# A change to a kernel

A Trainium2 kernel in raw Bass. Each change is traced through the code before it is run; then its result is given, and at the end why.

## The inputs

From the reference program:

~~~python
D_MODEL = 1024
BATCH = 1
SEQ = 256
DEPTH = 1
N_MEM = 256
SB_HEADS = 8
SB_HEAD_DIM = 64
SB_WIDTH = SB_HEADS * SB_HEAD_DIM
ML_HEADS = 4
ML_HEAD_DIM = 128
ML_WIDTH = ML_HEADS * ML_HEAD_DIM
ML_CONV = 4
ML_CHUNK = 128
XA_HEADS = 4
XA_HEAD_DIM = 128
XA_WIDTH = XA_HEADS * XA_HEAD_DIM
N_BRANCH = 3
D_FF = 2816
FF_CONV = 3
Q_BLOCK = 128
EPS = 1e-6
IN_SIZES = (SB_WIDTH, SB_WIDTH, SB_WIDTH, ML_WIDTH, ML_WIDTH, ML_WIDTH, ML_WIDTH,
            ML_HEADS, ML_HEADS, XA_WIDTH, N_BRANCH * D_MODEL)
IN_TOTAL = sum(IN_SIZES)
DEPTH_2 = 2
MEM_LEN = 256
HG_HEADS = 8
HG_KDIM = 128
HG_VDIM = 128
HG_QK_W = HG_HEADS * HG_KDIM
HG_WIDTH = HG_HEADS * HG_VDIM
HG_CHUNK = 64
MLA_HEADS = 8
MLA_NOPE = 64
MLA_ROPE = 32
MLA_VDIM = 64
MLA_WIDTH = MLA_HEADS * MLA_VDIM
MLA_Q_RANK = 256
MLA_KV_RANK = 128
ROPE_THETA = 10000.0
MEM_HEADS = 4
MEM_HDIM = 128
MEM_WIDTH = MEM_HEADS * MEM_HDIM
MIX_WIDTH = HG_WIDTH + MLA_WIDTH + MEM_WIDTH
IN_WIDTH = sum(IN_SIZES_2)
RMS_EPS = 1e-6
def setup_inputs(seed=0):
    out = dict(first_inputs(seed))
    for name, value in second_inputs(seed + 1).items():
        if name != "x":
            out[name + "_2"] = value
    return out
def setup_inputs(seed=0):
    import zlib
    import numpy as np
    out = dict(_drawn_inputs(seed))
    spreads = {}
    factors = {'g_mix': 3.499,
     'ml_conv_b': 8.0,
     'ml_b_i': 64.0,
     'ml_g_out': 8.0,
     'g_mem': 8.0,
     'xa_g_q': 8.0,
     'xa_g_k': 8.0,
     'g_ffn': 3.784,
     'ff_conv_b': 7.596,
     'mem_2': 6.149,
     'hgrn_lb_logits_2': 4.042,
     'hgrn_out_norm_2': 8.0,
     'mla_q_norm_2': 8.0,
     'mla_kv_norm_2': 8.0,
     'w_mla_uq_2': 4.52,
     'w_mla_uk_2': 5.019,
     'w_mla_uv_2': 2.892,
     'w_mem_k_2': 6.875,
     'w_mem_v_2': 5.94}
    for name, (base, spread) in spreads.items():
        noise = np.random.default_rng([zlib.crc32(name.encode()), seed]).standard_normal(out[name].shape)
        drawn = base * np.exp(spread * noise) if base else spread * noise
        out[name] = __import__('jax').numpy.asarray(drawn.astype(out[name].dtype))
    for name, factor in factors.items():
        out[name] = (out[name] * factor).astype(out[name].dtype)
    return out
~~~

## The kernel

This version passes the check below. Parts that the changes do not touch are left out, as marked.

~~~python
import contextlib
import math
import numpy as np
import concourse.bass as bass
from concourse import mybir
F32 = mybir.dt.float32
F32R = mybir.dt.float32r
U32 = mybir.dt.uint32
I32 = mybir.dt.int32
ALU = mybir.AluOpType
ACT = mybir.ActivationFunctionType
AX = mybir.AxisListType
P = 128
SEQ, DM = 256, 1024
NB = SEQ // P
KT = DM // P
EPS, LN_EPS, NEG = 1e-6, 1e-5, -1e30
LAYERS = 2
# ... lines 19 to 23 left out
FT = D_FF // P
# ... lines 25 to 29 left out
HALVES = (64, 32, 16, 8, 4, 2, 1)
SMALL = HALVES[2:]
def constants():
# ... lines 33 to 56 left out
    at, n = {}, 0
    for name, a in parts.items():
        at[name] = (n, n + a.shape[1])
# ... lines 60 to 75 left out
def piece_dims(loads):
    return loads[0][1], sum(n for _, _, n, _ in loads)
def wide(w, col, n=512, row=0, rows=DM):
    return [piece(w, r, 2, col, n) for r in range(row, row + rows, 2 * P)]
def block1_groups(a):
    w = a["w_in"][0]
    o = {}
    at = 0
# ... lines 84 to 105 left out
def layer_groups(a, L):
    w = a["w_in_2"][L]
    o = {}
    at = 0
# ... lines 110 to 130 left out
SLOTS = 4
class Signals:
    def __init__(self, new):
# ... lines 134 to 139 left out
        self.mem_in = new("mem_in")
        self.mem2_in = new("mem2_in")
        self.rows_in = new("rows_in")
        self.ln_in = new("ln_in")
        self.out_done = new("out_done")
# ... lines 145 to 147 left out
        self.mixed = new("mixed")
# ... lines 149 to 151 left out
        self.tree_ok = new("tree_ok")
        self.lb_a = new("lb_a")
# ... lines 154 to 159 stand in the diff
        self.tr_hi = new("tr_hi")
        self.xa_ss = new("xa_ss")
# ... lines 162 to 205 left out
        self.ff_l = new("ff_l")
# ... lines 207 to 245 left out
        self.ln_v = new("ln_v")
        self.ln_r = new("ln_r")
        self.eps_ok = new("eps_ok")
        self.merged = new("merged")
STAGES1, STAGES2 = 8, 6
# ... lines 251 to 254 left out
def stack_kernel(nc, a, out):
    groups = [((None, name), ps) for name, ps in block1_groups(a)]
    for L in range(LAYERS):
        groups += [((L, name), ps) for name, ps in layer_groups(a, L)]
    place, first, shape, pieces = {}, {}, {}, []
    for g, (key, ps) in enumerate(groups):
# ... lines 261 to 264 left out
    for c, loads in enumerate(pieces):
# ... lines 266 to 268 left out
    with ctx:
# ... lines 270 to 274 left out
        act_hi = sb("act_hi", [P, KT, SEQ], F32R)
        act_lo = sb("act_lo", [P, KT, SEQ], F32R)
        y_hi = sb("y_hi", [P, FT, SEQ], F32R)
        y_lo = sb("y_lo", [P, FT, SEQ], F32R)
        tree = sb("tree_r", [P, NB, 1 + len(HALVES), P], F32R)
        X = sb("X", [P, NB, DM])
        const = sb("const", [P, CONST.shape[1]])
        cols1 = sb("cols1", [P, 8, KT])
# ... lines 283 to 289 left out
        stat = sb("stat", [P, 256])
        epsb = sb("epsb", [P, 2])
        posi = sb("posi", [P, NB], I32)
        turns = sb("turns", [P, NB * ROPE // 2], I32)
        arena = sb("arena", [P, 16384])
# ... lines 295 to 312 left out
        def over(v, n):
            return v.unsqueeze(1).to_broadcast([v.shape[0], n, *v.shape[1:]])
# ... lines 315 to 321 left out
            def link(ins):
                count[0] += 1
                ins.then_inc(sem, 1)
                eng.wait_ge(sem, count[0])
            return link
        def done(name, L):
            return s.w_used, first[L, name] + len(shape[L, name])
        def out_of(name, L):
            g = place[L, name]
            return evac[g % 2], g // 2 + 1
        def bank(name, L=None):
            return proj[place[L, name] % 2][:, :, :]
        def tiles(name, L=None):
            return bank(name, L).rearrange("p b (j t) -> p (b j) t", t=SEQ)
        def stage(n, L):
            return s.mixed, n if L is None else STAGES1 + STAGES2 * L + n
        def pieces_until(name, L):
            return min(first[L, name] + len(shape[L, name]) + SLOTS, len(pieces))
        MEM = ar(4096, NB, DM)
        XN = ar(6144, NB, DM)
        QK, QKV = ar(0, 16, P), ar(2048, NB, 512)
# ... lines 343 to 370 left out
        LNG, LNB = ar(12288, DM), ar(13312, DM)
# ... lines 372 to 374 left out
        MEM_hi, MEM_lo = y_hi[:, 14:22, :], y_lo[:, 14:22, :]
        STG8, STG44, STG10, STG16 = arena[0:8, 0:1024], arena[0:44, 1024:1536], arena[0:10, 1536:1664], arena[0:16, 1664:1792]
        TREE_IN = ar(12288, 2048)
        def halves(mul, u, i):
            l = 4 * (u % 2) + i
            half = P if l == 0 else HALVES[l - 1]
            heads = slice(u // 2 * 2, u // 2 * 2 + 2)
            z, q, k = (x.rearrange("p h t -> p (h t)").rearrange("p (n s x) -> p n s x", s=2, x=half)
                       for x in (HZ[u % 2][:, i, :, :], HQT[:, heads, :], HKT[:, heads, :]))
            mul(z[:, :, 0, :], z[:, :, 0, :], k[:, :, 0, :], ALU.mult)
            return mul(z[:, :, 1, :], z[:, :, 1, :], q[:, :, 1, :], ALU.mult)
        block = ctx.enter_context(nc.Block())
# ... lines 387 to 403 stand in the diff
            pool.dma_start(gout[:, :], a["ml_g_out"].rearrange("l h d -> l (h d)").to_broadcast([P, 512])).then_inc(s.rows_in, 16)
# ... lines 405 to 409 left out
            for L in range(LAYERS):
                if L + 1 < LAYERS:
                    pool.wait_ge(*(stage(8, None) if L == 0 else stage(STAGES2, L - 1)))
# ... lines 413 to 421 left out
                pool.dma_start(LNG[:, :], a["ln_g_2"][L:L + 1, :].to_broadcast([P, DM])).then_inc(s.ln_in, 16)
                pool.dma_start(LNB[:, :], a["ln_b_2"][L:L + 1, :].to_broadcast([P, DM])).then_inc(s.ln_in, 16)
# ... lines 424 to 438 stand in the diff
                    if ready is not None:
                        ready(seen + k)
                    wh = whi[slot][:, 0:k * cols].rearrange("p (k c) -> p k c", c=cols)
                    wl = wlo[slot][:, 0:k * cols].rearrange("p (k c) -> p k c", c=cols)
                    last = None
                    if name.rstrip("0123456789") in FEATURE_MAJOR:
                        for j in range(cols // P):
                            o = o_feature[:, j, :]
                            for i in range(k):
                                begin, end = seen + i == 0, seen + i == total - 1
                                wc = slice(j * P, (j + 1) * P)
                                mm(o, wh[:, i, wc], hi[:, k0 + i, :], start=begin and j % 2 == 0, stop=False, skip_group_check=True)
                                mm(o, wh[:, i, wc], lo[:, k0 + i, :], start=False, stop=False, skip_group_check=True)
                                last = mm(o, wl[:, i, wc], hi[:, k0 + i, :], start=False, stop=end, skip_group_check=True)
                    else:
                        for b in range(NB):
                            o = o_token[:, b, 0:cols]
                            tb = slice(b * P, (b + 1) * P)
                            for i in range(k):
                                begin, end = seen + i == 0, seen + i == total - 1
# ... lines 459 to 464 stand in the diff
            def turn(n, src, tile0=0):
                for k in range(tile0, tile0 + n):
                    for b in range(NB):
                        last = nc.tensor.transpose(mix[:, k // 2, (k % 2) * SEQ + b * P:(k % 2) * SEQ + (b + 1) * P], src(k, b), ident)
                    if k % 2 or k == tile0 + n - 1:
                        last.then_inc(s.tr_done, 1)
# ... lines 471 to 500 left out
                nc.tensor.transpose(mix[:, 1, v * 44:(v + 1) * 44], STG44[:, v * P:(v + 1) * P], ident[0:44, 0:44])
# ... lines 502 to 512 stand in the diff
            project("xaq", None, act_hi, act_lo)
            project("sbq", None, act_hi, act_lo)
            pe.wait_ge(s.xa_n, 1)
            for j in range(8):
                for b in range(NB):
                    last = nc.tensor.transpose(mix[:, j // 2, (j % 2) * SEQ + b * P:(j % 2) * SEQ + (b + 1) * P], QK[:, (j // 4) * 8 + b * 4 + j % 4, :], ident)
# ... lines 519 to 526 left out
            pe.wait_ge(*out_of("sbv", None))
            for grp, more in enumerate((("mlq", "mlk"), ("mlv", "mlo"))):
                if grp:
                    pe.wait_ge(s.sb_yl, 1)
                else:
                    pe.wait_ge(*stage(4, None))
# ... lines 533 to 553 left out
            pe.wait_ge(*stage(5, None))
# ... lines 555 to 580 left out
            pe.wait_ge(*out_of("mlv", None))
# ... lines 582 to 592 left out
            pe.wait_ge(*stage(6, None))
# ... lines 594 to 599 left out
            for c in range(2):
                project(f"out1{c}", None, y_hi, y_lo, 8)
            pe.wait_ge(s.mem2_ok, 1)
            project("memk", None, MEM_hi, MEM_lo)
            pe.wait_ge(s.merged, 4)
            turn(KT, lambda k, b: MERGED[:, b, k * P:(k + 1) * P])
            pe.wait_ge(*stage(7, None))
# ... lines 607 to 631 stand in the diff
                pe.wait_ge(*out_of("memq", L))
                attend_scores(lambda h: MQT[:, h, :], lambda h: MKT[:, h, :])
                project("ckv", L, act_hi, act_lo)
                attend_turn(1 + L, MP)
                project("mlag", L, act_hi, act_lo)
                attend_values(1 + L, lambda m, h: MV[:, m, h * P:(h + 1) * P], MPT)
                pe.wait_ge(*stage(2, L))
# ... lines 639 to 643 left out
                pe.wait_ge(*stage(3, L))
# ... lines 645 to 703 left out
                def products(u):
# ... lines 705 to 709 left out
                    Z = HZ[u % 2]
                    for hd in range(2):
                        h = 2 * pair + hd
                        if four == 0:
                            z = Z[:, 0, hd, :]
                            last = mm(mix[:, 2, hd * P:(hd + 1) * P], z[:, 0:P], z[:, P:SEQ], start=True, stop=True)
                            for b in range(NB):
                                z = Z[:, 1, hd, b * P:(b + 1) * P]
                                at = SEQ + (2 * hd + b) * 64
                                mm(mix[0:64, 2, at:at + 64], z[:, 0:64], z[:, 64:P], start=True, stop=True)
                                z, at = Z[:, 2, hd, b * P:(b + 1) * P], (2 * hd + b) * 32
                                for n in range(2):
                                    mm(mix[64 * n:64 * n + 32, 3, at:at + 32], z[:, 64 * n:64 * n + 32], z[:, 64 * n + 32:64 * n + 64], start=True, stop=True)
                        for l in ((3,) if four == 0 else (4, 5, 6, 7, 8)):
                            zk, zq = (Z[:, l % 4, hd, :],) * 2 if l < 8 else (HKT[:, h, :], HQT[:, h, :])
                            at_bank, at = (3, P) if l == 3 else (2, (l - 4) * P) if l < 8 else (3, 0)
# ... lines 726 to 745 left out
                    pe.wait_ge(s.hg_sq, 4 * L + n + 1)
                    mm(mix[:, n, :], ones, HSQ[:, 2 * n:2 * n + 2, :], start=True, stop=True).then_inc(s.hg_ss, 1)
# ... lines 748 to 755 stand in the diff
                layer(L)
        @block.scalar
        def _(act):
            fn = nc.scalar.activation
            split = [0]
            def split_until(n):
                while split[0] < n:
                    c = split[0]
                    slot = c % SLOTS
                    act.wait_ge(w_loaded[slot], loaded[c])
                    if c >= SLOTS:
                        act.wait_ge(s.w_used, c - SLOTS + 1)
                    w = dims[c][0] * dims[c][1]
                    fn(whi[slot][:, 0:w], raw[slot][:, 0:w], ACT.Copy).then_inc(s.w_hi, 1)
                    split[0] += 1
            def leave(name, L, dst, func=ACT.Copy):
                split_until(pieces_until(name, L))
                act.wait_ge(*done(name, L))
                if name.rstrip("0123456789") in FEATURE_MAJOR:
                    src = tiles(name, L)
                else:
                    src = bank(name, L)[:, :, 0:piece_dims(shape[L, name][0])[1]]
                fn(dst, src, func).then_inc(out_of(name, L)[0], 1)
# ... lines 779 to 794 stand in the diff
            def attend_exp(i, PB, scale):
                for h in range(4):
                    act.wait_ge(s.at_m, 4 * i + h + 1)
                    for b in range(NB):
                        n = 2 * h + b
                        fn(PB[:, n, :], mix[:, h, b * SEQ:(b + 1) * SEQ], ACT.Exp, bias=stat[:, 80 + n:81 + n], scale=scale,
                           accum_out=stat[:, 88 + n:89 + n]).then_inc(s.at_e, 1)
            def attend_turned(i, PT):
                for h in range(4):
                    act.wait_ge(s.at_t, 4 * i + h + 1)
                    fn(PT[:, 2 * h:2 * h + 2, :], mix[:, h, :].rearrange("p (m t) -> p m t", m=2), ACT.Copy).then_inc(s.at_tk, 1)
            def attend_out(i, PB, y0, gated):
                for n in range(2):
                    if gated:
                        act.wait_ge(s.at_g, 2 * (i - 1) + n + 1)
                        src = PB[:, 2 * n:2 * n + 2, :]
                    else:
                        act.wait_ge(s.at_y, 2 * i + n + 1)
                        src = mix[:, n, :].rearrange("p (h t) -> p h t", h=2)
                    fn(y_hi[:, y0 + 2 * n:y0 + 2 * n + 2, :], src, ACT.Copy).then_inc(s.at_yh, 1)
            link = links(act, s.act_chain)
            act.dma_start(const[:, 0:P], a["const"][:, 0:P]).then_inc(s.ident_in, 16)
            for v, src in enumerate((a["g_mix"][0], a["g_mem"][0], a["g_ffn"][0])):
                act.dma_start(STG8[:, v * P:(v + 1) * P], src.rearrange("(j p) -> j p", p=P)).then_inc(s.params, 16)
# ... lines 819 to 825 left out
            act.dma_start(STG10[1:2, :], a["xa_g_k"]).then_inc(s.params, 16)
            act.dma_start(STG10[2:4, :], a["hgrn_out_norm_2"]).then_inc(s.params, 16)
# ... lines 828 to 848 stand in the diff
            LBX = stat[:, 96:112]
            link(fn(stat[:, 112:128], LBX, ACT.Abs))
            link(fn(stat[:, 112:128], stat[:, 112:128], ACT.Exp, scale=-1.0))
            fn(stat[:, 112:128], stat[:, 112:128], ACT.Ln, bias=1.0).then_inc(s.lb_b, 1)
# ... lines 853 to 856 left out
            rsqrt(stat[:, 16:32], stat[:, 0:16], XA_D, EPS, None).then_inc(s.xa_r, 1)
            leave("sbq", None, SBQK[:, 0:4, :])
            for j in range(8):
                if j % 2 == 0:
                    act.wait_ge(s.xa_t, j // 2 + 1)
                fn(QKT[:, j, :], mix[:, j // 2, (j % 2) * SEQ:(j % 2 + 1) * SEQ], ACT.Copy, scale=cols3[:, j // 4:j // 4 + 1]).then_inc(s.xa_tk, 1)
# ... lines 863 to 867 left out
            act.wait_ge(*stage(4, None))
            for grp in range(2):
# ... lines 870 to 873 left out
                fn(SBA, z, ACT.Abs, scale=SB_D ** -0.5).then_inc(s.sb_a, 1)
                act.wait_ge(s.sb_a, grp + 1)
                link(fn(SBA, SBA, ACT.Exp, scale=-1.0))
                fn(SBA, SBA, ACT.Ln, bias=1.0).then_inc(s.sb_l, 1)
# ... lines 878 to 882 left out
                fn(SBA, SBB, ACT.Exp, scale=SB_D ** -0.5).then_inc(s.sb_x, 1)
# ... lines 884 to 888 left out
                fn(y_hi[:, 4 + 2 * grp:6 + 2 * grp, :], mix[:, 0, :].rearrange("p (j t) -> p j t", t=SEQ), ACT.Copy).then_inc(s.sb_yh, 1)
            split_until(pieces_until("if", None))
            act.wait_ge(*out_of("if", None))
# ... lines 892 to 895 left out
            fn(l8, l8, ACT.Ln, bias=1.0).then_inc(s.ml_ln, 1)
            def gate(br, c, before=None):
                if before is not None:
                    act.wait_ge(*out_of(f"out{before}{c}", None))
# ... lines 900 to 902 left out
            fn(ROWS[3][0:4, :], ROWS[2][0:4, :], ACT.Exp, scale=-1.0).then_inc(s.ml_em, 1)
# ... lines 904 to 907 left out
            fn(MLD, MLD, ACT.Exp).then_inc(s.ml_de, 1)
# ... lines 909 to 911 left out
            rsqrt(stat[:, 56:64], stat[:, 48:56], ML_D, EPS, None).then_inc(s.ml_r, 1)
# ... lines 913 to 915 left out
            act.wait_ge(*stage(6, None))
# ... lines 917 to 923 left out
            act.wait_ge(*out_of("out11", None))
            leave("memk", None, MKT)
            turned("merged", None, KT, act_hi, lambda k: 1.0)
            for c in range(2):
# ... lines 928 to 934 stand in the diff
                act.wait_ge(*out_of(f"up{c}", None))
                fn(FU[c % 2][:, 2:4, :], FU[c % 2][:, 2:4, :], ACT.Silu).then_inc(s.ff_s, 1)
            def hidden_upper(c):
                act.wait_ge(s.ff_m, c + 1)
                fn(y_hi[:, 2 * c:2 * c + 2, :], FG[c % 2], ACT.Copy).then_inc(s.ff_h, 1)
            for c in range(FT // 2):
# ... lines 941 to 944 left out
                act.wait_ge(*done(name, None))
                if c >= 2:
                    act.wait_ge(s.ff_m, c - 1)
                for j in range(4):
                    t = 2 * c + j % 2 + FT * (j // 2)
                    last = fn(FU[c % 2][:, j, :], tiles(name)[:, j, :], ACT.Identity, scale=cols2[:, 2, t:t + 1], bias=cols2[:, 3, t:t + 1])
                last.then_inc(s.ff_c, 1)
                if c:
# ... lines 953 to 963 stand in the diff
                attend_exp(1 + L, MP, XA_D ** -0.5)
                leave("ckv", L, CK)
                attend_turned(1 + L, MPT)
                leave("mlag", L, LGT, ACT.Silu)
                attend_out(1 + L, MP, 0, True)
                act.wait_ge(*out_of("ckv", L))
# ... lines 970 to 976 left out
                fn(stat[:, 68:72], stat[:, 68:72], ACT.Exp, scale=-0.5).then_inc(s.ck_ss, 1)
# ... lines 978 to 984 left out
                act.wait_ge(*done("uk", L))
                for b in range(NB):
                    last = fn(LK[:, b, :, 0:NOPE], bank("uk", L)[:, b, :].rearrange("p (h d) -> p h d", h=MLA_H), ACT.Copy)
                last.then_inc(out_of("uk", L)[0], 1)
# ... lines 989 to 992 left out
                for n, dst in enumerate((LQT, LKT)):
                    for pr in range(4):
                        act.wait_ge(s.mla_t, 8 * L + 4 * n + pr + 1)
                        fn(dst[0:QK_D, 2 * pr:2 * pr + 2, :], mix[0:QK_D, pr, :].rearrange("p (h t) -> p h t", h=2), ACT.Copy).then_inc(s.mla_tk, 1)
                leave("hgf0", L, HF[:, 0:4, :])
                for grp in range(2):
# ... lines 999 to 1011 left out
                    fn(y_hi[:, 8 + 2 * grp:10 + 2 * grp, :], LY, ACT.Copy).then_inc(s.mla_yh, 1)
                    if grp == 0:
                        act.wait_ge(*out_of("hgf0", L))
                        act.wait_ge(*out_of("hgf1", L))
                        link(fn(HT, HF, ACT.Abs))
                        link(fn(HT, HT, ACT.Exp, scale=-1.0))
                        fn(HT, HT, ACT.Ln, bias=1.0).then_inc(s.hg_l, 1)
                act.wait_ge(*stage(4, L))
# ... lines 1020 to 1022 left out
                fn(HX, HX, ACT.Ln, bias=1.0).then_inc(s.hg_v, 1)
# ... lines 1024 to 1030 left out
                for n in range(4):
                    fn(LF_hi[:, n // 2, (n % 2) * 512:(n % 2 + 1) * 512], mix[:, n, :], ACT.Copy).then_inc(s.hg_lh, 1)
                for u in range(UNITS):
                    if u >= 2:
                        act.wait_ge(s.hg_pr, 8 * L + u - 1)
                    for i in range(4):
                        act.wait_ge(s.hg_d, 32 * L + 4 * u + i + 1)
                        fn(HZ[u % 2][:, :, i // 2, (i % 2) * P:(i % 2 + 1) * P], mix[:, i % 2, :].rearrange("p (l t) -> p l t", l=4), ACT.Exp).then_inc(s.hg_e, 1)
                leave("hgg1", L, HGT[:, 4:8, :], ACT.Silu)
                act.wait_ge(s.hg_at, L + 1)
                for n in range(4):
# ... lines 1042 to 1044 left out
                    fn(HSQ[:, 2 * n:2 * n + 2, :], o, ACT.Square).then_inc(s.hg_sq, 1)
# ... lines 1046 to 1049 left out
                for n in range(4):
                    r = HR[:, 2 * n:2 * n + 2, :]
                    fn(r, r, ACT.Exp, scale=-0.5).then_inc(s.hg_r, 1)
                for n in range(4):
                    act.wait_ge(s.hg_y, 4 * L + n + 1)
# ... lines 1055 to 1063 stand in the diff
                layer(L)
        @block.vector
        def _(dve):
            tt, ts, stt = nc.vector.tensor_tensor, nc.vector.tensor_scalar, nc.vector.scalar_tensor_tensor
            copy = nc.vector.tensor_copy
            split = [0]
            def split_until(n):
                while split[0] < n:
                    c = split[0]
                    slot = c % SLOTS
                    w = dims[c][0] * dims[c][1]
                    dve.wait_ge(s.w_hi, c + 1)
                    tt(wlo[slot][:, 0:w], raw[slot][:, 0:w], f32(whi[slot][:, 0:w]), ALU.subtract).then_inc(s.w_lo, 1)
                    split[0] += 1
            def norm(i, src):
                dve.wait_ge(s.norm_r, i + 1)
# ... lines 1080 to 1097 stand in the diff
                    dve.wait_ge(s.at_s, 4 * i + h + 1)
                    m = stat[:, 80 + 2 * h:82 + 2 * h]
                    link(nc.vector.tensor_reduce(m, mix[:, h, :].rearrange("p (b m) -> p b m", b=2), AX.X, ALU.max, negate=True))
                    ts(m, m, scale, None, ALU.mult).then_inc(s.at_m, 1)
# ... lines 1102 to 1106 left out
            def attend_out(i, PB, y0, gate):
                for n in range(2):
                    hs = slice(2 * n, 2 * n + 2)
                    src = mix[:, n, :].rearrange("p (h t) -> p h t", h=2)
                    if gate is not None:
                        dve.wait_ge(s.at_y, 2 * i + n + 1)
                        tt(PB[:, hs, :], src, gate[:, hs, :], ALU.mult).then_inc(s.at_g, 1)
                        src = PB[:, hs, :]
# ... lines 1115 to 1118 left out
            def add_to_x(name, L):
                split_until(pieces_until(name, L))
                dve.wait_ge(*done(name, L))
                c = int(name[-1])
                x = X[:, :, c * 512:(c + 1) * 512]
                tt(x, bank(name, L), x, ALU.add).then_inc(out_of(name, L)[0], 1)
            link = links(dve, s.dve_chain)
            nc.vector.memset(epsb[:, 0:1], EPS)
            nc.vector.memset(epsb[:, 1:2], LN_EPS).then_inc(s.eps_ok, 1)
            dve.wait_ge(s.par_t, 1)
            copy(cols1[:, :, :].rearrange("p v k -> p (v k)"), mix[:, 0, 0:64])
            copy(cols2[:, :, :].rearrange("p v k -> p (v k)"), mix[:, 1, 0:176])
# ... lines 1131 to 1142 stand in the diff
            dve.wait_ge(s.consts, 16)
            LBX, LBL = stat[:, 96:112], stat[:, 112:128]
            tt(LBX[:, 0:8], lb[:, 0, :], lb[:, 1, :], ALU.subtract)
            tt(LBX[:, 8:16], lb[:, 1, :], lb[:, 0, :], ALU.subtract).then_inc(s.lb_a, 1)
# ... lines 1147 to 1171 left out
            ts(cos, cos, PI, -PI, ALU.min, ALU.max).then_inc(s.trig_in, 1)
# ... lines 1173 to 1175 left out
            for name in ("xak", "xaq"):
                dve.wait_ge(*out_of(name, None))
            link(tt(QK_SQ, QK, QK, ALU.mult))
            nc.vector.tensor_reduce(stat[:, 0:16], QK_SQ, AX.X, ALU.add).then_inc(s.xa_ss, 1)
            dve.wait_ge(s.xa_r, 1)
            tt(QK, QK, spread(stat[:, 16:32], P), ALU.mult).then_inc(s.xa_n, 1)
# ... lines 1182 to 1185 left out
            attend_out(0, XP, 0, None).then_inc(s.mixed, 1)
# ... lines 1187 to 1235 left out
            src, dst = 0, 1
            for n in range(8):
# ... lines 1238 to 1240 left out
                src, dst = dst, src
# ... lines 1242 to 1254 left out
            def branch(br, c):
                name, cols = f"out{br}{c}", slice(c * 512, (c + 1) * 512)
                split_until(pieces_until(name, None))
                dve.wait_ge(*out_of(f"gate{br}{c}", None))
                dve.wait_ge(*done(name, None))
                to = GTMP if br else MERGED[:, :, cols]
                tt(to, bank(name), GATE[:, :, cols], ALU.mult).then_inc(out_of(name, None)[0], 1)
                if br:
                    dve.wait_ge(*out_of(name, None))
                    tt(MERGED[:, :, cols], MERGED[:, :, cols], GTMP, ALU.add).then_inc(s.merged, 1)
# ... lines 1265 to 1269 left out
            tt(MLW, MLW, over(cst("causal"), 4), ALU.mult).then_inc(s.ml_w, 1)
# ... lines 1271 to 1281 left out
            nc.vector.tensor_reduce(stat[:, 48:56], MLSQ, AX.X, ALU.add).then_inc(s.ml_ss, 1)
# ... lines 1283 to 1288 left out
            turned("ml", None, 4, y_hi[:, 8:12, :], y_lo[:, 8:12, :], None).then_inc(s.mixed, 1)
            split_until(pieces_until("gate21", None))
            turned("mem2", None, KT, MEM_hi, MEM_lo, None).then_inc(s.mem2_ok, 1)
# ... lines 1292 to 1296 left out
                branch(1, c)
            split_until(pieces_until("memk", None))
# ... lines 1299 to 1305 stand in the diff
                dve.wait_ge(s.ff_s, c + 1)
                if c >= 2:
                    dve.wait_ge(s.ff_h, c - 1)
                tt(FG[c % 2], FU[c % 2][:, 0:2, :], FU[c % 2][:, 2:4, :], ALU.mult).then_inc(s.ff_m, 1)
            def hidden_lower(c):
                dve.wait_ge(s.ff_h, c + 1)
                y = slice(2 * c, 2 * c + 2)
                tt(y_lo[:, y, :], FG[c % 2], f32(y_hi[:, y, :]), ALU.subtract).then_inc(s.ff_l, 1)
            for c in range(FT // 2):
# ... lines 1315 to 1319 left out
                for d in (1, 2):
                    for j in range(4):
                        t = 2 * c + j % 2 + FT * (j // 2)
                        u = FU[c % 2][:, j, d:SEQ]
                        last = stt(u, tiles(name)[:, j, 0:SEQ - d], cols2[:, 2 - d, t:t + 1], u, ALU.mult, ALU.add)
                    if d == 1:
                        link(last)
                last.then_inc(out_of(name, None)[0], 1)
                if c:
# ... lines 1329 to 1338 stand in the diff
                for name in ("memq", "memg"):
                    split_until(pieces_until(name, L))
# ... lines 1341 to 1343 left out
                dve.wait_ge(*out_of("memg", L))
                attend_out(1 + L, MP, 0, MGT).then_inc(s.mixed, 1)
# ... lines 1346 to 1353 left out
                turned("c", L, 3, C_hi, C_lo, lambda k: cur[:, 1 + k:2 + k]).then_inc(s.mixed, 1)
                for name in ("hgq0", "uqa", "uqb", "uk", "uv"):
                    split_until(pieces_until(name, L))
                for name in ("uqa", "uqb", "uk"):
                    dve.wait_ge(*out_of(name, L))
# ... lines 1359 to 1468 left out
                for n in range(4):
                    o, hs = HO[:, 2 * n:2 * n + 2, :], slice(2 * n, 2 * n + 2)
                    dve.wait_ge(s.hg_r, 4 * L + n + 1)
                    link(stt(o, o, cur[:, 0:1], HR[:, hs, :], ALU.mult, ALU.mult))
                    tt(o, o, HGT[:, hs, :], ALU.mult).then_inc(s.hg_y, 1)
                for n in range(4):
                    hs = slice(2 * n, 2 * n + 2)
# ... lines 1476 to 1504 stand in the diff
                layer(L)
_INS = ["x", "mem", "g_mix", "w_in", "ml_conv_w", "ml_conv_b", "ml_b_i", "ml_b_f", "ml_g_out", "g_mem", "w_mem_kv",
# ... lines 1507 to 1522 left out
~~~

## The check

Each version is built for the chip and then run in the instruction-level simulator with its race detector on. The run must end, and the outputs must be finite and agree with the reference within bounds. A version can fail by a data race, a semaphore race, a deadlock, NaN or inf, wrong values, a read of memory that it has not written, or a refusal by the build. The simulator fills memory that was never written with NaN and refuses most reads of bytes that still belong to an earlier tile.

## Change 1, to the kernel above

~~~diff
--- before.py
+++ after.py
@@ -154,6 +154,11 @@
         self.lb_b = new("lb_b")
         self.trig_in = new("trig_in")
         self.trig_a = new("trig_a")
+        self.mem_r = new("mem_r")
+        self.mem_lo = new("mem_lo")
+        self.x_lo = new("x_lo")
+        self.tok_half = new("tok_half")
+        self.ln_x = new("ln_x")
         self.norm_r = new("norm_r")
         self.norm_x = new("norm_x")
         self.tr_done = new("tr_done")
@@ -387,17 +392,23 @@
         @block.sync
         def _(sp):
             for c, loads in enumerate(pieces):
+                if c == 1:
+                    for b in range(NB):
+                        sp.dma_start(MEM[:, b, :], a["mem"][0, b * P:(b + 1) * P]).then_inc(s.mem_in, 16)
                 if c >= SLOTS:
                     sp.wait_ge(s.w_lo, c - SLOTS + 1)
                 k, n = dims[c]
                 view = raw[c % SLOTS][:, 0:k * n].rearrange("p (k c) -> p k c", c=n)
                 for src, _, cols, shift in loads:
                     sp.dma_start(view[:, :, shift:shift + cols], src).then_inc(w_loaded[c % SLOTS], 16)
+            sp.wait_ge(s.ln_x, LAYERS)
+            sp.dma_start(out[0, 0:P], X[:, 0, :]).then_inc(s.out_done, 16)
             sp.wait_ge(*stage(STAGES2, LAYERS - 1))
-            sp.dma_start(out[0].rearrange("(b p) d -> p b d", p=P), X[:, :, :]).then_inc(s.out_done, 16)
-            sp.wait_ge(s.out_done, 16)
+            sp.dma_start(out[0, P:SEQ], X[:, 1, :]).then_inc(s.out_done, 16)
+            sp.wait_ge(s.out_done, 32)
         @block.gpsimd
         def _(pool):
+            pool.wait_ge(s.mem_in, 32)
             pool.dma_start(TREE_IN[:, :], a["tree"]).then_inc(s.tree_in, 16)
             pool.dma_start(rowbias[:, 0:4], a["ml_b_i"].to_broadcast([P, 4])).then_inc(s.rows_in, 16)
             pool.dma_start(rowbias[:, 4:8], a["ml_b_f"].to_broadcast([P, 4])).then_inc(s.rows_in, 16)
@@ -424,15 +435,17 @@
         @block.tensor
         def _(pe):
             mm = nc.tensor.matmul
-            def project(name, L, hi, lo, tile0=0, ready=None):
+            def project(name, L, hi, lo, tile0=0, ready=None, part=None, half=None):
                 g, ps, c0 = place[L, name], shape[L, name], first[L, name]
-                if g >= 2:
+                begin_at, end_at = part or (0, len(ps))
+                if g >= 2 and begin_at == 0:
                     pe.wait_ge(evac[g % 2], g // 2)
                 o_feature, o_token = tiles(name, L), bank(name, L)
-                k0 = tile0
                 total = sum(piece_dims(loads)[0] for loads in ps)
-                seen = 0
-                for n, loads in enumerate(ps):
+                seen = sum(piece_dims(loads)[0] for loads in ps[:begin_at])
+                k0 = tile0 + seen
+                for n in range(begin_at, end_at):
+                    loads = ps[n]
                     slot = (c0 + n) % SLOTS
                     pe.wait_ge(s.w_lo, c0 + n + 1)
                     k, cols = piece_dims(loads)
@@ -459,6 +472,8 @@
                                 mm(o, hi[:, k0 + i, tb], wh[:, i, :], start=begin, stop=False)
                                 mm(o, hi[:, k0 + i, tb], wl[:, i, :], start=False, stop=False)
                                 last = mm(o, lo[:, k0 + i, tb], wh[:, i, :], start=False, stop=end)
+                            if half is not None and n == len(ps) - 1 and b == 0:
+                                last.then_inc(half, 1)
                     last.then_inc(s.w_used, 1)
                     k0 += k
                     seen += k
@@ -502,11 +517,11 @@
             nc.tensor.transpose(mix[:, 2, 0:10], STG10, ident[0:10, 0:10])
             nc.tensor.transpose(mix[:, 2, 16:32], STG16, ident[0:16, 0:16]).then_inc(s.par_t, 1)
             pe.wait_ge(*stage(1, None))
+            pe.wait_ge(s.mem_in, 32)
+            turn(KT, lambda k, b: MEM[:, b, k * P:(k + 1) * P])
+            project("xak", None, MEM_hi, MEM_lo, ready=lambda k: pe.wait_ge(s.mem_lo, k))
+            pe.wait_ge(*stage(2, None))
             pe.wait_ge(s.norm_x, 1)
-            turn(KT, lambda k, b: XN[:, b, k * P:(k + 1) * P])
-            pe.wait_ge(*stage(2, None))
-            project("xak", None, MEM_hi, MEM_lo)
-            pe.wait_ge(s.norm_x, 2)
             turn(KT, lambda k, b: XN[:, b, k * P:(k + 1) * P])
             project("xav", None, MEM_hi, MEM_lo)
             pe.wait_ge(*stage(3, None))
@@ -607,25 +622,31 @@
             for c in range(2):
                 project(f"o{c}", None, act_hi, act_lo)
             project("memv", None, MEM_hi, MEM_lo)
-            pe.wait_ge(s.norm_x, 3)
+            pe.wait_ge(s.norm_x, 2)
             turn(KT, lambda k, b: XN[:, b, k * P:(k + 1) * P])
             pe.wait_ge(*stage(8, None))
             for c in range(FT // 2):
                 project(f"up{c}", None, act_hi, act_lo)
-            for c in range(2):
-                project(f"down{c}", None, y_hi, y_lo, ready=lambda k: pe.wait_ge(s.ff_l, (k + 1) // 2))
+            project("down0", None, y_hi, y_lo, ready=lambda k: pe.wait_ge(s.ff_l, (k + 1) // 2))
+            project("down1", None, y_hi, y_lo, part=(0, 5))
             def layer(L):
                 before = None if L == 0 else L - 1
-                for half in range(2):
-                    if L == 0:
-                        pe.wait_ge(*out_of(f"down{half}", None))
-                    elif half == 0:
-                        pe.wait_ge(*stage(STAGES2, L - 1))
-                    turn(KT // 2, lambda k, b: X[:, b, k * P:(k + 1) * P], half * KT // 2)
-                if L:
+                def x_ready(k):
+                    pe.wait_ge(s.x_lo, 8 * L + k)
+                if L == 0:
+                    pe.wait_ge(*out_of("down0", None))
+                    turn(KT // 2, lambda k, b: X[:, b, k * P:(k + 1) * P], 0)
+                    project("down1", None, y_hi, y_lo, part=(5, 11), half=s.tok_half)
+                    project("memq", L, act_hi, act_lo, ready=x_ready, part=(0, 2))
+                    pe.wait_ge(*out_of("down1", None))
+                    turn(KT // 2, lambda k, b: X[:, b, k * P:(k + 1) * P], KT // 2)
+                    project("memq", L, act_hi, act_lo, ready=x_ready, part=(2, 4))
+                else:
+                    pe.wait_ge(*stage(STAGES2, L - 1))
+                    turn(KT, lambda k, b: X[:, b, k * P:(k + 1) * P])
                     project("memv", L - 1, MEM_hi, MEM_lo)
+                    project("memq", L, act_hi, act_lo, ready=x_ready)
                 pe.wait_ge(*stage(1, L))
-                project("memq", L, act_hi, act_lo)
                 project("memg", L, act_hi, act_lo)
                 for name in ("memk", "memv"):
                     pe.wait_ge(*out_of(name, before))
@@ -748,8 +769,8 @@
                 for c in range(2):
                     project(f"mlaout{c}", L, y_hi, y_lo, 8)
                 pe.wait_ge(*stage(5, L))
-                for c in range(2):
-                    project(f"hgout{c}", L, y_hi, y_lo)
+                project("hgout0", L, y_hi, y_lo)
+                project("hgout1", L, y_hi, y_lo, half=s.tok_half)
                 if L + 1 < LAYERS:
                     project("memk", L, MEM_hi, MEM_lo)
             for L in range(LAYERS):
@@ -779,16 +800,16 @@
             def rsqrt(dst, src, n, eps, count):
                 link(fn(dst, src, ACT.Ln, bias=epsb[:, 0:1] if eps == EPS else epsb[:, 1:2], scale=1.0 / n))
                 return fn(dst, dst, ACT.Exp, scale=-0.5)
-            def norm(i, src):
+            def norm(src):
                 for b in range(NB):
                     last = fn(XN[:, b, :], src[:, b, :], ACT.Square, accum_out=stat[:, 64 + b:65 + b])
                 link(last)
                 rsqrt(stat[:, 66:68], stat[:, 64:66], DM, EPS, None).then_inc(s.norm_r, 1)
-            def turned(what, L, n, dst, scale):
+            def turned(what, L, n, dst, scale, at=0):
                 banks, _ = TURN1[what] if L is None else TURN2[what]
                 if L is not None:
                     banks += TURN1["end"][0] + TURN2["end"][0] * L
-                for k in range(n):
+                for k in range(at, at + n):
                     if k % 2 == 0:
                         act.wait_ge(s.tr_done, banks + k // 2 + 1)
                     fn(dst[:, k, :], mix[:, k // 2, (k % 2) * SEQ:(k % 2 + 1) * SEQ], ACT.Copy, scale=scale(k)).then_inc(s.tr_hi, 1)
@@ -828,21 +849,30 @@
             act.dma_start(STG10[4:8, :], a["mla_q_norm_2"].rearrange("l (j p) -> (l j) p", p=P)).then_inc(s.params, 16)
             act.dma_start(STG10[8:10, :], a["mla_kv_norm_2"]).then_inc(s.params, 16)
             act.dma_start(STG16[:, :], a["hgrn_lb_logits_2"].rearrange("l (j p) -> (l j) p", p=P)).then_inc(s.params, 16)
-            act.dma_start(MEM[:, :, :], a["mem"][0].rearrange("(b p) d -> p b d", p=P)).then_inc(s.mem_in, 16)
             act.dma_start(X[:, :, :], a["x"][0].rearrange("(b p) d -> p b d", p=P)).then_inc(s.x_in, 16)
             act.dma_start(const[:, P:], a["const"][:, P:]).then_inc(s.consts, 16)
             act.wait_ge(s.eps_ok, 1)
-            act.wait_ge(s.mem_in, 16)
-            norm(0, MEM)
-            split_until(SLOTS)
+            split_until(1)
             act.wait_ge(*stage(1, None))
             turned("mem", None, KT, MEM_hi, lambda k: cols1[:, 1, k:k + 1])
+            split_until(SLOTS)
+            MEM_SS, MEM_R = stat[:, 232:234], stat[:, 234:236]
+            for b in range(NB):
+                last = fn(XN[:, b, :], MEM[:, b, :], ACT.Square, accum_out=MEM_SS[:, b:b + 1])
+            link(last)
             act.wait_ge(s.x_in, 16)
-            act.wait_ge(*stage(2, None))
-            norm(1, X)
-            leave("xak", None, QK[:, 8:16, :].rearrange("p (b h) d -> p b (h d)", b=NB))
+            norm(X)
+            rsqrt(MEM_R, MEM_SS, DM, EPS, None).then_inc(s.mem_r, 1)
+            def leave_mem(name, dst):
+                split_until(pieces_until(name, None))
+                act.wait_ge(s.mem_r, 1)
+                act.wait_ge(*done(name, None))
+                for b in range(NB):
+                    last = fn(dst[:, b, :], bank(name)[:, b, :], ACT.Copy, scale=MEM_R[:, b:b + 1])
+                last.then_inc(out_of(name, None)[0], 1)
+            leave_mem("xak", QK[:, 8:16, :].rearrange("p (b h) d -> p b (h d)", b=NB))
             turned("h", None, KT, act_hi, lambda k: cols1[:, 0, k:k + 1])
-            leave("xav", None, QKV)
+            leave_mem("xav", QKV)
             act.wait_ge(s.tree_in, 16)
             fn(tree[:, :, :, :].rearrange("p b l t -> p (b l t)"), TREE_IN, ACT.Copy).then_inc(s.tree_ok, 1)
             act.wait_ge(s.lb_a, 1)
@@ -928,7 +958,7 @@
                 split_until(pieces_until(f"o{c}", None))
             for c in range(2):
                 act.wait_ge(*out_of(f"o{c}", None))
-            norm(2, X)
+            norm(X)
             leave("memv", None, MV)
             turned("ffn", None, KT, act_hi, lambda k: cols1[:, 2, k:k + 1])
             def hidden_gate(c):
@@ -953,11 +983,15 @@
                     hidden_upper(c - 1)
             hidden_gate(FT // 2 - 1)
             hidden_upper(FT // 2 - 1)
-            for c in range(2):
-                split_until(pieces_until(f"down{c}", None))
+            split_until(pieces_until("down0", None))
             def layer(L):
-                turned("x", L, KT, act_hi, lambda k: 1.0)
-                if L:
+                if L == 0:
+                    split_until(first[None, "down1"] + 5 + SLOTS)
+                    turned("x", L, KT // 2, act_hi, lambda k: 1.0)
+                    split_until(first[L, "memq"] + 2)
+                    turned("x", L, KT // 2, act_hi, lambda k: 1.0, KT // 2)
+                else:
+                    turned("x", L, KT, act_hi, lambda k: 1.0)
                     leave("memv", L - 1, MV)
                 leave("memq", L, MQT)
                 leave("memg", L, MGT, ACT.Silu)
@@ -1055,9 +1089,9 @@
                     fn(y_hi[:, 2 * n:2 * n + 2, :], HO[:, 2 * n:2 * n + 2, :], ACT.Copy).then_inc(s.hg_yh, 1)
                 for name in ("mlaout0", "mlaout1", "hgout0", "hgout1"):
                     split_until(pieces_until(name, L))
+                nc.scalar.preload_act_table(ACT.Sqrt)
                 act.wait_ge(s.ln_v, L + 1)
-                link(fn(stat[:, 76:78], stat[:, 72:76].rearrange("p (b m) -> p b m", m=2)[:, :, 1], ACT.Ln, bias=epsb[:, 1:2]))
-                fn(stat[:, 76:78], stat[:, 76:78], ACT.Exp, scale=-0.5).then_inc(s.ln_r, 1)
+                fn(stat[:, 76:78], stat[:, 72:76].rearrange("p (b m) -> p b m", m=2)[:, :, 1], ACT.Sqrt, bias=epsb[:, 1:2]).then_inc(s.ln_r, 1)
                 if L + 1 < LAYERS:
                     leave("memk", L, MKT)
             for L in range(LAYERS):
@@ -1080,18 +1114,20 @@
                 for b in range(NB):
                     last = ts(XN[:, b, :], src[:, b, :], stat[:, 66 + b:67 + b], None, ALU.mult)
                 last.then_inc(s.norm_x, 1)
-            def turned(what, L, n, hi, lo, scale):
+            def turned(what, L, n, hi, lo, scale, at=0, each=None):
                 _, ntiles = TURN1[what] if L is None else TURN2[what]
                 if L is not None:
                     ntiles += TURN1["end"][1] + TURN2["end"][1] * L
-                for k in range(n):
+                for k in range(at, at + n):
                     if k % 2 == 0:
-                        dve.wait_ge(s.tr_hi, ntiles + min(k + 2, n))
+                        dve.wait_ge(s.tr_hi, ntiles + min(k + 2, at + n))
                     src = mix[:, k // 2, (k % 2) * SEQ:(k % 2 + 1) * SEQ]
                     if scale is None:
                         last = tt(lo[:, k, :], src, f32(hi[:, k, :]), ALU.subtract)
                     else:
                         last = stt(lo[:, k, :], src, scale(k), f32(hi[:, k, :]), ALU.mult, ALU.subtract)
+                    if each is not None:
+                        last.then_inc(each, 1)
                 return last
             def attend_shares(i, PB, scale):
                 for h in range(4):
@@ -1131,12 +1167,13 @@
             copy(cols3[:, :], mix[:, 2, 0:10])
             copy(lb[:, 0:2, :].rearrange("p v k -> p (v k)"), mix[:, 2, 16:32]).then_inc(s.mixed, 1)
             dve.wait_ge(*stage(1, None))
-            dve.wait_ge(s.mem_in, 16)
-            norm(0, MEM)
+            split_until(1)
+            turned("mem", None, KT, MEM_hi, MEM_lo, lambda k: cols1[:, 1, k:k + 1], each=s.mem_lo)
+            dve.wait_ge(s.mem_lo, KT)
+            nc.vector.memset(stat[:, 236:237], 0.0).then_inc(s.mixed, 1)
             split_until(SLOTS)
-            turned("mem", None, KT, MEM_hi, MEM_lo, lambda k: cols1[:, 1, k:k + 1]).then_inc(s.mixed, 1)
             dve.wait_ge(s.x_in, 16)
-            norm(1, X)
+            norm(0, X)
             split_until(pieces_until("xak", None))
             turned("h", None, KT, act_hi, act_lo, lambda k: cols1[:, 0, k:k + 1]).then_inc(s.mixed, 1)
             split_until(pieces_until("xav", None))
@@ -1299,7 +1336,7 @@
             turned("merged", None, KT, act_hi, act_lo, None).then_inc(s.mixed, 1)
             for c in range(2):
                 add_to_x(f"o{c}", None)
-            norm(2, X)
+            norm(1, X)
             split_until(pieces_until("memv", None))
             turned("ffn", None, KT, act_hi, act_lo, lambda k: cols1[:, 2, k:k + 1]).then_inc(s.mixed, 1)
             def hidden(c):
@@ -1329,10 +1366,24 @@
                     hidden_lower(c - 1)
             hidden(FT // 2 - 1)
             hidden_lower(FT // 2 - 1)
-            for c in range(2):
-                add_to_x(f"down{c}", None)
+            add_to_x("down0", None)
             def layer(L):
-                link(turned("x", L, KT, act_hi, act_lo, None))
+                if L == 0:
+                    split_until(first[None, "down1"] + 5 + SLOTS)
+                    turned("x", L, KT // 2, act_hi, act_lo, None, each=s.x_lo)
+                    split_until(first[L, "memq"] + 2)
+                    for b in range(NB):
+                        if b:
+                            dve.wait_ge(*done("down1", None))
+                        else:
+                            dve.wait_ge(s.tok_half, 1)
+                        x = X[:, b, 512:1024]
+                        last = tt(x, bank("down1")[:, b, :], x, ALU.add)
+                    last.then_inc(out_of("down1", None)[0], 1)
+                    turned("x", L, KT // 2, act_hi, act_lo, None, KT // 2, s.x_lo)
+                else:
+                    turned("x", L, KT, act_hi, act_lo, None, each=s.x_lo)
+                dve.wait_ge(s.x_lo, 8 * L + 8)
                 ts(X[:, :, :], X[:, :, :], ALPHA, None, ALU.mult).then_inc(s.mixed, 1)
                 if L:
                     split_until(pieces_until("memv", L - 1))
@@ -1476,29 +1527,39 @@
                     dve.wait_ge(s.hg_yh, 4 * L + n + 1)
                     last = tt(y_lo[:, hs, :], HO[:, hs, :], f32(y_hi[:, hs, :]), ALU.subtract)
                 last.then_inc(s.mixed, 1)
-                for name in ("mlaout0", "mlaout1", "hgout0", "hgout1"):
+                for name in ("mlaout0", "mlaout1", "hgout0"):
                     add_to_x(name, L)
-                for c in range(2):
-                    dve.wait_ge(*out_of(f"hgout{c}", L))
                 st = stat[:, 128:152].rearrange("p (b c s) -> p b c s", b=NB, c=2)
+                dve.wait_ge(*out_of("hgout0", L))
                 for b in range(NB):
-                    for c in range(2):
-                        last = nc.vector.bn_stats(st[:, b, c, :], X[:, b, c * 512:(c + 1) * 512])
-                link(last)
-                for b in range(NB):
-                    last = nc.vector.bn_aggr(stat[:, 72 + 2 * b:74 + 2 * b], st[:, b, :, :])
-                last.then_inc(s.ln_v, 1)
-                dve.wait_ge(s.ln_r, L + 1)
-                for b in range(NB):
-                    last = ts(X[:, b, :], X[:, b, :], stat[:, 72 + 2 * b:73 + 2 * b], stat[:, 76 + b:77 + b], ALU.subtract, ALU.mult)
-                link(last)
-                dve.wait_ge(s.ln_in, 32 * L + 32)
-                link(tt(X[:, :, :], X[:, :, :], over(LNG, NB), ALU.mult))
+                    nc.vector.bn_stats(st[:, b, 0, :], X[:, b, 0:512])
                 copy(cur[:, 0:1], cols3[:, 3:4])
                 copy(cur[:, 1:3], cols3[:, 6:8])
                 copy(cur[:, 3:4], cols3[:, 9:10])
                 copy(cur[:, 4:20], lb[:, 2:4, :].rearrange("p v k -> p (v k)"))
-                tt(X[:, :, :], X[:, :, :], over(LNB, NB), ALU.add).then_inc(s.mixed, 1)
+                split_until(pieces_until("hgout1", L))
+                for b in range(NB):
+                    if b:
+                        dve.wait_ge(*done("hgout1", L))
+                    else:
+                        dve.wait_ge(s.tok_half, L + 2)
+                    x = X[:, b, 512:1024]
+                    last = tt(x, bank("hgout1", L)[:, b, :], x, ALU.add)
+                    if b:
+                        last.then_inc(out_of("hgout1", L)[0], 1)
+                        dve.wait_ge(*out_of("hgout1", L))
+                    else:
+                        link(last)
+                    link(nc.vector.bn_stats(st[:, b, 1, :], x))
+                    last = nc.vector.bn_aggr(stat[:, 72 + 2 * b:74 + 2 * b], st[:, b, :, :])
+                last.then_inc(s.ln_v, 1)
+                dve.wait_ge(s.ln_r, L + 1)
+                link(nc.vector.reciprocal(stat[:, 76:78], stat[:, 76:78]))
+                dve.wait_ge(s.ln_in, 32 * L + 32)
+                for b in range(NB):
+                    x = X[:, b, :]
+                    link(stt(x, x, stat[:, 72 + 2 * b:73 + 2 * b], LNG, ALU.subtract, ALU.mult))
+                    stt(x, x, stat[:, 76 + b:77 + b], LNB, ALU.mult, ALU.add).then_inc(s.mixed if b else s.ln_x, 1)
                 if L + 1 < LAYERS:
                     split_until(pieces_until("memk", L))
             for L in range(LAYERS):
~~~

### Trace

1. The diff in order:
- Five semaphores: `mem_r`, `mem_lo`, `x_lo`, `tok_half`, `ln_x`.
- sync: two `mem` loads after piece 0 (`mem_in` to 32); the store of `X` is split in two. pool waits for `mem_in` 32 before `TREE_IN`.
- PE `project`: `part` and `half`. PE transposes raw `MEM`; `norm_x` waits become 1 and 2; `down1` is cut 5+6 and `memq` 2+2 in layer 0.
- ACT: `norm` loses its index; `MEM_SS`, `MEM_R` use `stat` 232:236; `leave_mem`; `turned` gains `at`; Sqrt replaces Ln/Exp, with a table preload.
- DVE: `turned` gains `at`, `each`; a memset of `stat[:, 236:237]` carries stage 2; the `down1` and `hgout1` adds go per token block; the layer norm becomes two `stt` per block.

2. Load of `MEM`. Two DMAs give 2 × 16, and PE and pool both wait for 32, the full total, so no partial count satisfies them. ACT reads `MEM` in Square with no `mem_in` wait of its own. Is that ordered? ACT first runs `turned("mem", ...)`, which waits on `tr_done`; PE raised it after `pe.wait_ge(s.mem_in, 32)`. Ordered through PE.

3. Start-up progress. sync issues piece 0, MEM, pieces 1 to 3, then waits for `w_lo` 1. ACT splits piece 0, waits for stage 1, evacuates the MEM tiles, then splits to 4. DVE splits 1, forms eight low tiles (`mem_lo` 1..8), then splits to 4. PE `xak` asks `w_lo` 1..4 and `mem_lo` 2,4,6,8. All arrive without needing `xak` finished. ACT then runs `norm(X)` before `leave_mem("xak")`, so DVE's wait for `norm_r` 1 is met before DVE splits pieces 4 to 7.

4. Does PE overwrite `mix` early? The `h` transposes follow stage 2, raised by a memset after `dve.wait_ge(s.mem_lo, KT)`. DVE has read all eight tiles by then, each after ACT's `tr_hi`. Stage 1 similarly protects the parameter transposes. `mixed` still counts 1, 2, 3 there.

5. XN. ACT writes Squares of MEM there, then Squares of X, on one queue that the Trainium skill's PSUM page calls strict FIFO, with a `link` between. DVE writes XN only after `norm_r`. PE reads after `norm_x` 1. The `norm` calls now number two on each side: `norm(0, X)` and `norm(1, X)` against `norm_r` 1, 2.

6. Values of memory K and V. The rms factor is per token, so it commutes with the projection. `leave_mem` scales `bank(name)[:, b, :]` by `MEM_R[:, b:b + 1]`; xak and xav are token-major, as their destinations show. `g_mem` stays in the tile scale. `MEM_R` comes from Ln, link, Exp, and ACT waits for `mem_r` 1. The destination `QK[:, 8:16]` covers columns 1024:2048, over STG44, but the transposes that read it precede `xak` on PE. Whether other left-out code uses `stat` 232:237 is not printed.

7. `project` with `part`. For `down1`, 22 tiles make 11 pieces. Part (0,5): `seen` 0..10; part (5,11): `seen` starts at 10, `k0` 10, ends at 22, so `start` occurs at tile 0 and `stop` at 21. The evac wait is only in the first part. `down0` already waited for every `ff_l`, so the first part needs no ready.

8. `memq` parts: tiles 0..3 with `x_lo` 2, 4; tiles 4..7 with 6, 8. ACT's `turned` with at=4 waits for `tr_done` base+3, base+4; PE's two half turns supply base+2 then base+4. DVE waits for `tr_hi` base + min(k+2, 4), then base+6, base+8. Consistent.

9. Slot circulation, counting D as `first` of `down1`. DVE and ACT reach D+4 through `down0`, then D+9, whose last piece D+8 needs `w_used` D+5: five pieces, exactly part (0,5). That part needs `w_lo` D+5, from piece D+4 which needs only `w_used` D+1. PE then waits for `out_of("down0")`, raised before the D+9 split, and transposes. Pieces D+5..D+8 run on the nine already split. Next target `memq`+2 = D+13 needs `w_used` D+9, which those four supply. PE then has `w_lo` for all of `down1` and `memq` 0, 1. Does PE stall before the adds? `memq` tiles 0..3 need `x_lo` 4, raised before the second split. The last `memq` pieces are split after the second half turn, and DVE's `X` scaling waits only for `x_lo` 8. No cycle.

10. `tok_half`. It rises on the last b=0 matmul of the last piece: `down1` 1, `hgout1` 2 and 3; waits are 1 and L+2. DVE then reads `bank[:, 0, :]` while PE writes `[:, 1, :]`: 512 fp32 apart, 2 KiB, separate PSUM banks. The PSUM page says TensorE matmuls complete in program order, so every b=0 write has landed. b=1 waits for `done`.

11. Could `X` be scaled while PE still transposes it? `x_lo` 8 follows `tr_hi`, which follows `tr_done` of all X transposes. Layer 1 uses 16 likewise, and PE's `memq` there waits for `x_lo` 10..16. Stage 1 is still awaited before the next use of `mix`.

12. Layer norm. bn_stats of the first halves waits for `out_of("hgout0")`. For b=0 the add is linked; for b=1 it is waited through `out_of`. Each second bn_stats is linked before bn_aggr, and DVE is strict FIFO, so the first-half statistics are complete too. ACT's Sqrt reads variances after `ln_v`; DVE takes a linked reciprocal. (x−mean)·g, then ·rstd+b, equals the old formula. The in-place `stt` pair is linked. All operands are [P, DM] or [P, 1] in SBUF at partition 0. The VectorE page warns of stale scalars without a wait: the links cover it.

13. `split_until(pieces_until("hgout1", L))` may wait for all of `hgout1` at L=0; PE needs none of DVE's later work for that. `cur` is rewritten earlier, but the `cur[:, 0:1]` reads precede on DVE, with `hg_yh` between.

14. Stores: `ln_x` reaches 2 only after block 0 of the second layer, and block 1 follows stage 6. `out_done` 32 is the sum. LNG and LNB readers end before `mixed`, as the reload requires; pool lines 413 to 421 are left out.

15. `preload_act_table(ACT.Sqrt)` touches no named buffer; the Trainium skill does not say what this builder call checks. The riskiest new access is DVE reading block 0 of `down1` while PE fills block 1, closed by `dve.wait_ge(s.tok_half, 1)` and separate banks. No fault followed from any step; the forecast is a pass, with residual doubt on unseen `stat` columns and the preload.

Verdict before the run: it passes the check (chance of passing: 83 in 100).

### Result

The version passed the check.

## Why change 1 passed

A near version failed with a data race:

~~~text
RaceCondition: Single-core race (core 0)
WRITE(arena) without proper synchronization with prior op WRITE(arena) which is Activation instruction #33, but this WRITE is only synchronized with Activation instructions through #32.
Prior Instruction I-8422 : ACT Activation out=[dt.float32@arena_set+6144:[[16384, 128], [1, 1024]], dt.float32@stat_set+232:[[256, 128], [1, 1]]] in=[dt.float32@arena_set+4096:[[16384, 128], [1, 1024]], 0, 1, 0] func=ActivationFunctionType.Square 
[cut]
~~~

From that version to this one:

~~~diff
--- before.py
+++ after.py
@@ -857,10 +857,10 @@
             turned("mem", None, KT, MEM_hi, lambda k: cols1[:, 1, k:k + 1])
             split_until(SLOTS)
-            act.wait_ge(s.x_in, 16)
-            norm(X)
             MEM_SS, MEM_R = stat[:, 232:234], stat[:, 234:236]
             for b in range(NB):
                 last = fn(XN[:, b, :], MEM[:, b, :], ACT.Square, accum_out=MEM_SS[:, b:b + 1])
             link(last)
+            act.wait_ge(s.x_in, 16)
+            norm(X)
             rsqrt(MEM_R, MEM_SS, DM, EPS, None).then_inc(s.mem_r, 1)
             def leave_mem(name, dst):
~~~

The easiest place to break is `XN`, a scratch buffer with two writers. At start-up ACT puts throwaway squares there, once for `MEM` and once for `X`. DVE then writes the normalised `X` there with `ts(XN[:, b, :], ...)`, and PE transposes that.

DVE's only gate against those squares is `dve.wait_ge(s.norm_r, i + 1)`, raised by the Exp that ends `norm(X)`. The gate covers ACT compute issued up to that Exp and nothing later. In the passing version the `MEM` squares and their `link(last)` stand before `norm(X)`, so `norm_r` covers them too.

The near version issues `norm(X)` first and the `MEM` squares after it. I-8422 is such a square: it writes `arena_set+6144` (`XN`, block 0), reads `arena_set+4096` (`MEM`) and accumulates in `stat_set+232` (`MEM_SS`). The message says the later write is synchronised with ACT only through #32, while I-8422 is #33. #32 is likely the `norm_r` Exp. The later writer is cut off; it is likely DVE's `ts`.

The deciding rule comes from the message, with the code's semaphores: a wait orders only what precedes its increment. On a chip (not run) a late square could overwrite normalised `X` before PE reads it.

The trace in hindsight. Step 5 decided it: it put the `MEM` squares, the link and the `X` squares ahead of `norm_r`, and DVE's writes after it, which is the order the near version breaks. Step 15 chose the `tok_half` read of `down1` as the riskiest access; the near version broke on `XN`, where step 5 had already looked. The pass settles, for the simulator, the doubts on `stat` columns 232:237 and on `preload_act_table`. Steps 6 and 14 marked left-out lines. The piece counts of step 9 assume that `memq` follows `down1` directly, which the left-out group lists decide. With that, D+9 and D+13 recount correctly.

To carry over. When a second pass through a shared scratch buffer is added on one engine, check that its writes are issued before the increment on which the other engine waits before it overwrites that buffer.
